# A change to a kernel

A Trainium2 kernel in Tile. Each change is traced through the code before it is run; then its result is given, and at the end why.

## The inputs

From the reference program:

~~~python
D_MODEL = 1024
BATCH = 1
SEQ = 512
DEPTH = 2
DEC_BATCH = 8
DEC_SEQ = 8
PAST_LEN = 2048
PAGE_SIZE = 128
N_META = 16
D_FF = 2816
SSD_HEADS = 8
SSD_HEAD_DIM = 64
SSD_INNER = SSD_HEADS * SSD_HEAD_DIM
SSD_GROUPS = 2
SSD_STATE = 64
SSD_CONV = 4
SSD_CONV_DIM = SSD_INNER + 2 * SSD_GROUPS * SSD_STATE
CHUNK = 128
SB_HEADS = 8
SB_HEAD_DIM = 64
SB_WIDTH = SB_HEADS * SB_HEAD_DIM
BLOCK_Q = 128
D_MIX = SSD_INNER + SB_WIDTH
IN_COLS = SSD_INNER + SSD_CONV_DIM + SSD_HEADS + 3 * SB_WIDTH
EPS = 1e-6
kernel_name = 'hymba_ssd_stickbreaking_macaron_step'
~~~

The reference program's inputs, by name, type and shape:

~~~text
x_prompt: float32 [1, 512, 1024]
x_sample: float32 [8, 8, 1024]
cache_k: float32 [2, 160, 128, 8, 64]
cache_v: float32 [2, 160, 128, 8, 64]
state_ssm: float32 [2, 8, 8, 64, 64]
state_conv: float32 [2, 8, 3, 768]
page_table: int32 [8, 16]
meta_tokens: float32 [16, 1024]
norm_ffn1: float32 [2, 1024]
ffn1_w_gu: float32 [2, 1024, 5632]
ffn1_w_down: float32 [2, 2816, 1024]
norm_mix: float32 [2, 1024]
w_in: float32 [2, 1024, 2824]
conv_w: float32 [2, 4, 768]
conv_b: float32 [2, 768]
dt_bias: float32 [2, 8]
A_log: float32 [2, 8]
D_skip: float32 [2, 8]
ssd_norm: float32 [2, 512]
q_norm: float32 [2, 64]
k_norm: float32 [2, 64]
sb_bias: float32 [2, 8]
sb_out_norm: float32 [2, 512]
w_out: float32 [2, 1024, 1024]
norm_ffn2: float32 [2, 1024]
ffn2_w_gu: float32 [2, 1024, 5632]
ffn2_w_down: float32 [2, 2816, 1024]
~~~

## The kernel

This version passes the check below. Parts that the changes do not touch are left out, as marked.

~~~python
from contextlib import ExitStack, contextmanager, nullcontext
import numpy as np
import concourse.bass as bass
import concourse.tile as tile
from concourse import mybir
F32 = mybir.dt.float32
F32R = mybir.dt.float32r
BF16 = mybir.dt.bfloat16
I32 = mybir.dt.int32
AF = mybir.ActivationFunctionType
ALU = mybir.AluOpType
PSUM = bass.MemoryType.PSUM
DRAM = bass.MemoryType.DRAM
D = 1024
KD = 8
DFF = 2816
NTOK = 592
NPHYS = 160
BIG = -30000.0
FAR = -1e20
CHUNKS = [(0, 16), (16, 128), (144, 128), (272, 128), (400, 128), (528, 64)]
def const_arrays():
# ... lines 23 to 31 left out
    same = q64[:, None] // 8 == q64[None, :] // 8
# ... lines 33 to 38 left out
    sm = np.zeros((128, 8))
# ... lines 40 to 53 left out
    same = q64[:, None] // 8 == q64[None, :] // 8
# ... lines 55 to 72 left out
def pack(d):
    off, o = {}, 0
    for k, v in d.items():
        off[k] = (o, v.shape[1])
        o += v.shape[1]
    return off, np.ascontiguousarray(np.concatenate(list(d.values()), 1))
ORDER = "dts conv k z scan kfin vout P0-8 P8-10 P10-12 mix newk tail kout xload".split()
PRI = {"gemm": 508, "scan": 0, "kfin": 1140, "newk": 2458, "dts": 0, "gemm:k": 0, "gemm:conv": 199, "gemm:wo": 693, "tail": 799, "gemm:z": 1391}
UNIT = {
# ... lines 82 to 88 left out
class Kern:
    def __init__(self, tc, ctx, I, O, CA, CM):
        self.tc, self.nc, self.I, self.O = tc, tc.nc, I, O
        self.CA, self.CM = CA, CM
        pool = lambda name, bufs, **kw: ctx.enter_context(tc.tile_pool(name=name, bufs=bufs, **kw))
        self.cp = pool("cp", 1)
        self.ap = pool("ap", 14)
        self.xp = pool("xp", 1)
        self.hp_ = pool("xh", 16)
        self.wp = pool("wp", 3)
        self.tp = pool("tp", 6)
        self.kv = pool("kv", 2)
        self.sm = pool("sm", 2)
# ... lines 102 to 107 left out
    def cst(self, shape, name, dt=F32):
        return self.cp.tile(shape, dt, name=name)
    def act(self, name, shape=None, dt=F32):
        return self.ap.tile(shape or [128, NTOK], dt, name=name, tag="a")
    def tmp(self, name, shape=None, dt=F32):
        return self.tp.tile(shape or [128, 620], dt, name=name, tag="t")
    XTAGS = ["dec", "dec", "hx", "hx", "e2", "xd", "xe", "yt"]
    def hidden(self, name):
        self.nh = (getattr(self, "nh", 0) + 1) % 16
        if self.nh < 2:
            return self.kv.tile([128, NTOK], F32R, name=name, tag="kn", bufs=6)
        return self.ap.tile([128, NTOK], F32R, name=name, tag="a")
    def ssd(self, name, shape, tag=None):
        tag = tag or name
        return self.xp.tile(shape, F32, name=name, tag=tag, bufs=self.XTAGS.count(tag))
    def xtiles(self):
        self.X = [self.xp.tile([128, NTOK], F32, name=f"x{k}", tag=t, bufs=self.XTAGS.count(t))
                  for k, t in enumerate(self.XTAGS)]
    def half(self, name, dt=F32R, shape=None):
        return self.hp_.tile(shape or [128, NTOK], dt, name=name, tag="xh")
    def small(self, name, shape, dt=F32, bufs=None):
        return self.sm.tile(shape, dt, name=name, tag=name, bufs=bufs)
    WIDE, NARROW, PAST = ("g", "pm", "g", "pm", "g", "sc"), ("g",), ("sc", "pw", "po")
    def bank(self, name, shape=None, cycle=None):
        cycle = cycle or self.cycle
        self.turn += 1
        tag = cycle[self.turn % len(cycle)]
        pool = {"g": self.pg, "pm": self.pm}.get(tag, self.pq)
        return pool.tile(shape or [128, 512], F32, name=name, tag=tag)
    def pair(self, name, cycle=None):
        return [self.bank(f"{name}{h}", None, cycle) for h in range(2)]
    def own(self, tag, shape):
        return self.pq.tile(shape, F32, name=tag, tag=tag)
    def mis(self, shape, name="mis"):
        return self.pm.tile(shape, F32, name=name, tag="pm")
    @contextmanager
    def together(self, after=()):
        self.grp, self.after = [], list(after)
        yield
        g, self.grp = self.grp, None
        sync, order = (mybir.DependencyInfo(c, mybir.DependencyReason.DATA)
# ... lines 149 to 151 left out
        for i in made[self.seen:]:
            for o in i.outs:
                ap = getattr(o, "bass_ap", None)
                if ap is not None and i.name not in names:
                    self.writers.setdefault(ap.tensor.name, []).append(i.name)
        self.seen = len(made)
        first = g[0]
        of = lambda i: [a.bass_ap.tensor.name for a in i.ins if getattr(a, "bass_ap", None) is not None]
        own = set(of(first))
        need = [w for t in dict.fromkeys(t for i in g[1:] for t in of(i)) if t not in own for w in self.writers.get(t, [])[-8:]]
        for w in dict.fromkeys(need):
            self.tc.add_manual_dep(first, w, sync, reason="together")
        for i in self.after:
            self.tc.add_manual_dep(first, i.name, order, reason="together")
        for x, y in zip(g, g[1:]):
            self.tc.add_manual_dep(y, x.name, order, reason="together")
    def mm(self, *a, **k):
        if not self.grp:
            i = self.nc.tensor.matmul(*a, **k).ins
        else:
            with self.tc.high_priority(100000):
                i = self.nc.tensor.matmul(*a, **k).ins
        if self.grp is not None:
            self.grp.append(i)
        return i
    def cols(self, c0, n):
        self.c0, self.n = c0, n
        self.c1 = c0 + 2 * n
    def hv(self, t):
        return t[:, self.c0:self.c1].rearrange("p (a n) -> p a n", a=2)
    def each(self, ps, t):
        tv = self.hv(t)
        return [(ps[h][:, 0:self.n], tv[:, h, :]) for h in range(2)]
    def times_r(self, ps, t, P=128):
        tv, rv = self.hv(t), self.hv(self.R)
        for h in range(2):
            self.nc.vector.tensor_tensor(tv[0:P, h, :], ps[h][0:P, 0:self.n], rv[0:P, h, :], ALU.mult)
    def setup(self):
        nc, I = self.nc, self.I
# ... lines 191 to 210 left out
        nc, I = self.nc, self.I
# ... lines 212 to 228 left out
    def setup_rest(self):
        nc, I = self.nc, self.I
# ... lines 231 to 248 left out
        nc.vector.tensor_copy(d2[0:8, 0:128].rearrange("p (h d) -> p h d", h=2),
                              dk[0:8, 0:2].unsqueeze(2).to_broadcast([8, 2, 64]))
        dpt = self.mis([128, 8], "dpt")
        nc.tensor.transpose(dpt, d2[0:8, 0:128], self.ident[0:8, 0:8])
        self.dcol = self.cst([128, 8], "dcol")
        nc.vector.tensor_copy(self.dcol, dpt)
        self.hp = self.cst([128, 48], "hp")
        for i, nm in enumerate(("dt_bias", "A_log", "sb_bias")):
            nc.sync.dma_start(self.hp[:, i * 16:(i + 1) * 16],
                              I[nm].rearrange("l h -> (l h)").partition_broadcast(128))
# ... lines 259 to 287 left out
        nc.vector.tensor_copy(vf, ptv)
        nc.vector.tensor_scalar(kf, kf, 128.0, self.c_koff, ALU.mult, ALU.add)
        nc.vector.tensor_scalar(vf, vf, 128.0, self.c_voff, ALU.mult, ALU.add)
        nc.vector.tensor_scalar(kf, kf, 0.5, None, ALU.mult)
        nc.vector.tensor_scalar(vf, vf, 0.5, None, ALU.mult)
        self.kidx, self.vidx = [], []
        for l in range(2):
            ki = self.cst([128, 8, 8], f"ki{l}", I32)
            nc.vector.scalar_tensor_tensor(ki, kf.unsqueeze(2).to_broadcast([128, 8, 8]), float(l * NPHYS * 64),
                                           self.c_kt16[:, 0:8].unsqueeze(1).to_broadcast([128, 8, 8]),
                                           ALU.add, ALU.add)
            vi = self.cst([128, 32, 2], f"vi{l}", I32)
            nc.vector.scalar_tensor_tensor(vi, vf.unsqueeze(2).to_broadcast([128, 32, 2]), float(l * NPHYS * 64),
                                           self.c_kt16[:, 0:2].unsqueeze(1).to_broadcast([128, 32, 2]),
                                           ALU.add, ALU.add)
            self.kidx.append(ki)
            self.vidx.append(vi)
# ... lines 305 to 321 left out
    def pcl(self, nm, l, k):
        c, per = self.pcol[nm]
        c += l * per + k
        return self.par[:, c:c + 1]
    def load_x(self):
        nc, I = self.nc, self.I
        self.xtiles()
        src = [(I["meta_tokens"], 16, 0)]
        xp = I["x_prompt"][0]
# ... lines 331 to 333 left out
        toks = [(self.kv.tile([128, 1024], F32, name="xt", tag="kn", bufs=6), n, c) for _, n, c in src]
# ... lines 335 to 339 left out
        for k in range(KD):
            ps = self.pair("xps")
            for t, n, c in toks:
                o = ps[0][:, c:c + n] if c < 400 else ps[1][:, c - 400:c - 400 + n]
                nc.tensor.transpose(o, t[0:n, k * 128:k * 128 + 128], self.ident[0:n, 0:n])
            nc.vector.tensor_copy(self.X[k][:, 0:400], ps[0][:, 0:400])
            nc.scalar.activation(self.X[k][:, 400:592], ps[1][:, 0:192], AF.Copy)
            if k == 0:
                self.split0 = self.split(self.raw0, 4, 0)
            self.norm_tile(k, "norm_ffn1", 0, nc.gpsimd if k in (1, 3, 5) else nc.vector,
                           None if k % 2 else nc.gpsimd)
    def store_y(self, h):
        nc = self.nc
        for b in range(5):
            n = 128 if b < 4 else 64
            c = 16 + 128 * b
            ps = self.bank("yps", None, self.PAST)
            for k in range(4):
                nc.tensor.transpose(ps[0:n, k * 128:k * 128 + 128], self.X[4 * h + k][:, c:c + n], self.ident)
            dst = self.O["y_prompt"][0, b * 128:(b + 1) * 128, :] if b < 4 else \
                self.O["y_sample"].rearrange("b t d -> (b t) d")
            y = self.tmp("y", [128, 512])
            if b % 2:
                nc.scalar.activation(y[0:n, :], ps[0:n, :], AF.Copy)
            else:
                nc.vector.tensor_copy(y[0:n, :], ps[0:n, :])
            nc.sync.dma_start(dst[:, h * 512:(h + 1) * 512], y[0:n, :])
    def split_f(self, src, k):
        nc = self.nc
        a, b = self.c0, self.c1
        self.XH[k], self.XL[k] = self.half("mh"), self.half("ml")
        nc.scalar.activation(self.XH[k][:, a:b], src[:, a:b], AF.Copy)
        nc.vector.tensor_tensor(self.XL[k][:, a:b], src[:, a:b], self.XH[k][:, a:b].bitcast(F32), ALU.subtract)
    def norm_tile(self, k, nm, l, eng=None, sqeng=None):
        nc = self.nc
        a, b = self.c0, self.c1
        x = self.X[k]
        gain = self.pcl(nm, l, k)
        self.XH[k], self.XL[k] = self.half("xh"), self.half("xl")
        nc.scalar.activation(self.XH[k][:, a:b], x[:, a:b], AF.Copy, scale=gain)
        nc.vector.scalar_tensor_tensor(self.XL[k][:, a:b], x[:, a:b], gain, self.XH[k][:, a:b].bitcast(F32),
                                       ALU.mult, ALU.subtract)
        sq = self.tmp("sq")
        if sqeng:
            sqeng.tensor_tensor(sq[:, a:b], x[:, a:b], x[:, a:b], ALU.mult)
        else:
            nc.scalar.activation(sq[:, a:b], x[:, a:b], AF.Square)
        if k == 0:
            self.acc = sq
        elif k == KD - 1:
            self.sq = sq
        else:
            (eng or nc.vector).tensor_tensor(self.acc[:, a:b], self.acc[:, a:b], sq[:, a:b], ALU.add)
    def groups(self):
        return [self.c0 + 128 * i for i in range(4)] + [self.c1 - 128]
    def sums(self, A, B, x, w, t, sel):
        n = self.c1 - self.c0 - 512
        for p, c, m in ((A, self.c0, 512), (B, self.c0 + 512, n)):
            self.nc.tensor.matmul(p[w * x:w * x + w, 0:m], sel, t[:, c:c + m], start=True, stop=True)
            yield
    def by_token(self, A, B, wait):
        nc = self.nc
        n = self.c1 - self.c0
        s = self.tmp("sums")
        nc.scalar.activation(s[:, 0:512], A, AF.Copy)
        nc.scalar.activation(s[:, 512:n], B[:, 0:n - 512], AF.Copy)
        for _ in range(wait):
            yield
        for i in range(4):
            nc.tensor.transpose(A[:, 128 * i:128 * i + 128], s[:, 128 * i:128 * i + 128], self.ident)
            yield
        nc.tensor.transpose(B, s[:, n - 128:n], self.ident)
        yield
    def tok(self, nm, dt=F32, n=8, bufs=1):
        return self.small(nm, [128, 5, 8], dt, bufs)[:, :, 0:n]
    def gather_sums(self, A, B, n, w):
        nc = self.nc
        v = self.tok("rv", n=n)
        pA, pB = A.rearrange("p (g c) -> p g c", c=128), B.unsqueeze(1)
        for p, o in ((pA, v[:, 0:4]), (pB, v[:, 4:5])):
            if w:
                u = p[:, :, ::w]
                k = 128 // w
                s = self.tok("rs", n=4)[:, 0:p.shape[1]]
                nc.vector.tensor_copy(s[:, :, 0:k], u)
                while k > n:
                    k //= 2
                    d = o if k == n else s[:, :, 0:k]
                    nc.vector.tensor_tensor(d, s[:, :, 0:2 * k:2], s[:, :, 1:2 * k:2], ALU.add)
            else:
                nc.vector.tensor_copy(o.rearrange("p g (m u) -> p g m u", u=2),
                                      p.rearrange("p g (m c) -> p g m c", c=32)[:, :, :, 0:2])
        return v
    def rsqrt(self, v, n, inv):
        nc = self.nc
        y, w, hi, lo = self.tok("ry", n=n), self.tok("rw", n=n), self.tok("rhi", F32R, n), self.tok("rlo", F32R, n)
        nc.vector.tensor_scalar(v, v, inv, 1e-6, ALU.mult, ALU.add)
        nc.vector.tensor_scalar(y.bitcast(I32), v.bitcast(I32), -0.5, float(0x5f3759df), ALU.mult, ALU.add)
        for _ in range(3):
            nc.vector.tensor_tensor(w, y, y, ALU.mult)
            nc.vector.scalar_tensor_tensor(w, w, -0.5, v, ALU.mult, ALU.mult)
            nc.vector.scalar_tensor_tensor(y, w, 1.5, y, ALU.add, ALU.mult)
        nc.vector.tensor_copy(hi, y)
        nc.vector.tensor_tensor(lo, y, hi.bitcast(F32), ALU.subtract)
        return y, (hi, lo, y)
    def spread(self, out, r, i, j, w):
        n = 128 // w
        parts, one = (r[0:2], self.identr) if w == 1 else (r[2:3], self.ident)
        for x, part in enumerate(parts):
            for u in range(w):
                self.mm(out[n * u:n * u + n], part[:, i, j + u:j + u + 1].to_broadcast([128, n]), one,
                        start=(x == 0), stop=(x == len(parts) - 1), skip_group_check=True)
            yield
    def spread_all(self, r, j, w, A, B):
        for i in range(4):
            yield from self.spread(A[:, 128 * i:128 * i + 128], r, i, j, w)
        yield from self.spread(B, r, 4, j, w)
    def both(self, A, B, t):
        a, b = self.c0, self.c1
        return [(A, t[:, a:a + 512]), (B[:, 128 - (b - a - 512):128], t[:, a + 512:b])]
    def factor(self, squares, inv, wait):
        nc = self.nc
        R = self.R = self.cp.tile([128, NTOK], F32, name="R", tag="R")
        rt = self.rt = self.small("rt", [128, 5, 1], bufs=1)
        def flow():
            for _ in range(wait[0]):
                yield
            A, B = self.own("po", [128, 512]), self.own("pw", [128, 128])
            w = 128 // len(squares)
            for x, s in enumerate(squares):
                yield from self.sums(A, B, x, w, s, self.c_ones.to_broadcast([128, w]))
            yield from self.by_token(A, B, wait[1])
            y, r = self.rsqrt(self.gather_sums(A, B, 1, w), 1, inv)
            nc.vector.tensor_copy(rt, y)
            for _ in range(wait[2]):
                yield
            yield from self.spread_all(r, 0, 1, A, B)
            for p, o in self.both(A, B, R):
                nc.scalar.activation(o, p, AF.Copy)
            self.hold = False
        self.hold = True
        self.flows.append(flow())
    def norm_end(self):
        self.factor([self.acc, self.sq], 1.0 / D, (8, 0, 20))
        self.acc = self.sq = None
    def raw(self, src, r0, nk, c0, ncol):
        t = self.wp.tile([128, 4, 256], F32, name="raw", tag="raw", bufs=3)
        self.nc.sync.dma_start(t[:, 0:nk, 0:ncol],
                               src[r0:r0 + nk * 128, c0:c0 + ncol].rearrange("(k p) c -> p k c", p=128))
        return t
    def split(self, t, nk, j):
        nc = self.nc
        hi = self.wp.tile([128, 4, 128], F32R, name="whi", tag="whi", bufs=3)
        lo = self.wp.tile([128, 4, 128], F32R, name="wlo", tag="wlo", bufs=3)
        s = t[:, 0:nk, j * 128:(j + 1) * 128]
        nc.scalar.activation(hi[:, 0:nk], s, AF.Copy)
        nc.vector.tensor_tensor(lo[:, 0:nk], s, hi[:, 0:nk].bitcast(F32), ALU.subtract)
        return hi, lo
    def mm3(self, ps, hi, lo, nk, XH, XL, first, last):
        nc = self.nc
        for h in range(2):
            for k in range(nk):
                for i, (w, x) in enumerate(((hi, XH[k]), (hi, XL[k]), (lo, XH[k]))):
                    nc.tensor.matmul(ps[h][:, 0:self.n], w[:, k, :], self.hv(x)[:, h, :],
                                     start=(first and k == 0 and i == 0),
                                     stop=(last and k == nk - 1 and i == 2))
                    self.step()
    def step(self):
        for f in list(self.flows):
            if next(f, self) is self:
                self.flows.remove(f)
    def drain(self):
        while self.flows:
            self.step()
    def ahead(self, what=None, unit=None):
        if not self.p0:
            return nullcontext()
        now = self.tc.cur_priority - self.p0
        u = UNIT.get(f"{what or self.gn}{unit}") if unit is not None else None
        if u is not None:
            return self.tc.high_priority(now - u)
        if what and unit is not None:
            return nullcontext()
        d = PRI.get(what) if what else PRI.get("gemm:" + self.gn, PRI["gemm"])
        return nullcontext() if d is None else self.tc.high_priority(max(0, now - d))
    def gemm(self, src, r0, nk, c0, XH, XL, done, wide=2):
        kcs = []
        k = 0
        while k < nk:
            n = min(4, nk - k)
            kcs.append((k, n))
            k += n
        raws = {}
# ... lines 533 to 536 left out
        def part(k, n, m, ps):
            if k not in raws:
                raws[k] = self.raw0 or self.raw(src, r0 + k * 128, n, c0, wide * 128)
                self.raw0 = None
            with self.ahead(None, base + m):
                hi, lo = self.split0 or self.split(raws[k], n, m)
                self.split0 = None
            self.mm3(ps, hi, lo, n, XH[k:], XL[k:], k == 0, k + n == nk)
        wait = self.wait_done
        for m in range(wide):
            ps = self.pair("g")
            for k, n in kcs:
                part(k, n, m, ps)
            wait.append((done, m, ps))
            if not self.hold:
                with self.ahead(None, base + m):
                    for f, i, p in wait:
                        f(i, p)
                wait.clear()
    def ffn(self, wgu, wdn, after, between=None):
        nc = self.nc
        a, b = self.c0, self.c1
        R = self.R
        XH, XL = list(self.XH), list(self.XL)
        for j0, nj in ((0, 8), (8, 8), (16, 6)):
            HH, HL, gs = [], [], []
            def gate(m, ps):
                g = self.tmp("gs")
                self.times_r(ps, g)
                nc.scalar.activation(g[:, a:b], g[:, a:b], AF.Silu)
                gs.append(g)
            def up(m, ps):
                u = self.tmp("us")
                self.times_r(ps, u)
                nc.vector.tensor_tensor(u[:, a:b], u[:, a:b], gs.pop(0)[:, a:b], ALU.mult)
                hh, hl = self.hidden("hh"), self.hidden("hl")
                nc.scalar.activation(hh[:, a:b], u[:, a:b], AF.Copy)
                nc.vector.tensor_tensor(hl[:, a:b], u[:, a:b], hh[:, a:b].bitcast(F32), ALU.subtract)
                HH.append(hh)
                HL.append(hl)
# ... lines 577 to 580 left out
            for mp in range(4):
                def down(mi, ps):
                    x = self.X[2 * mp + mi]
                    for p, v in self.each(ps, x):
                        nc.vector.scalar_tensor_tensor(v, p, 0.5, v, ALU.mult, ALU.add)
                    if j0 == 16:
                        after(2 * mp + mi)
# ... lines 588 to 590 left out
    def mixer(self, l):
        nc, I, O = self.nc, self.I, self.O
        win = I["w_in"][l]
        R = self.R
        XH, XL = list(self.XH), list(self.XL)
        spill = self.dr.tile([KD, 128, NTOK], F32, name=f"spill{l}")
# ... lines 597 to 599 left out
        S = {}
# ... lines 601 to 607 left out
        OT = q
        c0 = self.c0, self.n
        c1 = (16, 288) if l == 1 else c0
        def heads_k():
            S["k"] = self.heads(win, 1800, "k")
        def gate():
            self.cols(*c1)
            self.gate_in(win)
            self.cols(*c0)
        def mix():
            self.cols(*c1)
            self.gates()
            self.mix_ssd()
            self.cols(*c0)
        def xload():
            self.xtiles()
            for k in range(KD):
                nc.sync.dma_start(self.X[k], spill[k])
        steps = {"dts": lambda: self.dts(win), "conv": lambda: self.conv(win), "scan": self.scan,
                 "k": heads_k, "z": gate,
                 "kfin": lambda: self.head_norm(S["k"], "k_norm", ("g",)), "vout": self.v_out,
                 "mix": mix, "kout": lambda: self.k_out(S["k"]), "xload": xload,
                 "tail": lambda: self.prompt_tail(q, S["k"]), "newk": lambda: self.new_keys(q, S["k"])}
        for st in ORDER:
            self.gn = st
            with self.ahead(st if st[0] != "P" else "prompt"):
                if st[0] == "P":
                    self.prompt_attn(q, S["k"], OT, *[int(x) for x in st[1:].split("-")])
                else:
                    steps[st]()
        self.gn = "wo"
        self.cols(*c1)
        wo = I["w_out"][l]
        def odone(m, ps):
            x = self.X[m]
            for p, v in self.each(ps, x):
                nc.vector.tensor_tensor(v, p, v, ALU.add)
        MH, ML = list(self.XH), list(self.XL)
        for mp in range(4):
            self.gemm(wo, 0, 4, mp * 256, MH, ML, lambda m, ps: odone(2 * mp + m, ps))
        nc.vector.tensor_tensor(self.oP, self.oP, self.tn, ALU.mult)
        nc.vector.tensor_tensor(self.oP, self.oP, self.on, ALU.add)
        for m in range(4):
            nc.vector.tensor_copy(OT[m][:, 512:528], self.tail[:, m, :])
            nc.vector.tensor_copy(OT[m][:, 528:592], self.oP[:, m, :])
        self.p0 = None
        self.cycle = self.WIDE
        self.mix_sb(OT)
        MH, ML = list(self.XH), list(self.XL)
        def last(m, ps):
            t = self.tmp("ot")
            self.times_r(ps, t)
            x = self.X[m]
            a, b = self.c0, self.c1
            nc.vector.tensor_tensor(x[:, a:b], x[:, a:b], t[:, a:b], ALU.add)
            self.norm_tile(m, "norm_ffn2", l, nc.gpsimd)
        for mp in range(4):
            self.gemm(wo, 512, 4, mp * 256, MH[4:], ML[4:], lambda m, ps, mp=mp: last(2 * mp + m, ps))
        self.norm_end()
    def queries(self, win):
        nc, l = self.nc, self.l
        q = []
        g = self.pcl("q_norm", l, 0)
        A, B = self.own("sc", [128, 512]), self.own("pw", [128, 512])
        wait = (0, 16, 20)
        def flow(m, s):
            for _ in range(wait[0]):
                yield
            yield from self.sums(A, B, m, 32, s, self.c_half)
            if m < 3:
                return
            yield from self.by_token(A, B[:, 0:128], wait[1])
            v = self.gather_sums(A, B[:, 0:128], 8, 0)
            rt2 = self.tok("rt2", n=1)
            nc.vector.tensor_tensor(rt2, self.rt, self.rt, ALU.mult)
            nc.vector.tensor_tensor(v, v, rt2.to_broadcast([128, 5, 8]), ALU.mult)
            y, r = self.rsqrt(v, 8, 1.0 / 64)
            self.r8, self.nr8 = (self.small(n, [128, 5, 8], bufs=1) for n in ("r8", "nr8"))
            for _ in range(wait[2]):
                yield
            hb = B.rearrange("p (m t) -> p m t", m=4)
            for i in range(4):
                yield from self.spread(hb[:, i], r, 4, 2 * i, 2)
            nc.vector.tensor_scalar(self.r8, y, 0.125, None, ALU.mult)
            nc.vector.tensor_scalar(self.nr8, y, -0.125, None, ALU.mult)
            self.qs, self.qt = self.small("qs", [128, 4, 64], bufs=1), self.small("qt", [128, 4, 32], bufs=1)
            for i in range(4):
                nc.vector.tensor_tensor(self.qs[:, i], q[i][:, 528:592], hb[:, i, 64:128], ALU.mult)
            qd = self.dr.tile([128, 256], F32, name=f"qd{l}")
            nc.sync.dma_start(qd, self.qs.rearrange("p m t -> p (m t)"))
            self.rep = self.cp.tile([128, 4, 4, 64], F32, name="rep", tag="rep")
            for a in range(4):
                nc.sync.dma_start(self.rep[32 * a:32 * a + 32].rearrange("p b m t -> p b (m t)"),
                                  qd.rearrange("(b p) x -> p b x", p=32))
            for i in range(4):
                nc.vector.tensor_tensor(self.qt[:, i], q[i][:, 496:528], hb[:, i, 32:64], ALU.mult)
        def done(m, ps):
            t, s = self.act("q"), self.tmp("hsq")
            for (p, v), (_, w), h in zip(self.each(ps, t), self.each(ps, s), range(2)):
                nc.scalar.activation(w, p, AF.Square)
                nc.vector.scalar_tensor_tensor(v, p, g, self.hv(self.R)[:, h, :], ALU.mult, ALU.mult)
            q.append(t)
            self.flows.append(flow(len(q) - 1, s))
        for p in range(2):
            self.gemm(win, 0, 8, 1288 + p * 256, self.XH, self.XL, done)
        return q
    def heads(self, win, c0, nm):
        T = []
        def done(m, ps):
            t = self.act(nm)
            self.times_r(ps, t)
            T.append(t)
        for p in range(2):
            self.gemm(win, 0, 8, c0 + p * 256, self.XH, self.XL, done)
        return T
    def head_norm(self, T, gain, cycle):
        nc = self.nc
        A, B = self.bank("ss", None, cycle), self.bank("ss", None, cycle)
        a, b = self.c0, self.c1
        run = lambda g: [None for _ in g]
        for m, t in enumerate(T):
            s = self.tmp("hsq")
            nc.scalar.activation(s[:, a:b], t[:, a:b], AF.Square)
            run(self.sums(A, B, m, 32, s, self.c_half))
        run(self.by_token(A, B[:, 0:128], 0))
        _, r = self.rsqrt(self.gather_sums(A, B[:, 0:128], 8, 0), 8, 1.0 / 64)
        g = self.pcl(gain, self.l, 0)
        B = self.bank("hb", [128, 4, 128], cycle)
        for m in range(4):
            A = self.bank("hb", None, cycle)
            with self.together():
                run(self.spread_all(r, 2 * m, 2, A, B[:, m]))
            for p, v in self.both(A, B[:, m], T[m]):
                nc.vector.scalar_tensor_tensor(v, v, g, p, ALU.mult, ALU.mult)
    def tok_major(self, tiles, c, n, out):
        nc = self.nc
        ps = self.bank("tm")
        for m in range(4):
            nc.tensor.transpose(ps[0:n, m * 128:(m + 1) * 128], tiles[m][:, c:c + n], self.ident)
        nc.scalar.activation(out[0:n, :], ps[0:n, :], AF.Copy)
    def kv_dst(self, nm, b):
        if b < 5:
            n = 128 if b < 4 else 16
            return self.O[nm + "_prompt"][self.l, 0, b * 128:b * 128 + n].rearrange("t h d -> t (h d)"), b * 128, n
        return self.O[nm + "_sample"][self.l].rearrange("b t h d -> (b t) (h d)"), 528, 64
    def k_out(self, k):
        for b in range(6):
            dst, c, n = self.kv_dst("k", b)
            t = self.tmp("ko", [128, 512])
            self.tok_major(k, c, n, t)
            self.nc.sync.dma_start(dst, t[0:n, :])
    def values(self, win):
        nc, l = self.nc, self.l
        ps = [self.bank("v") for _ in range(5)]
        for kp in range(4):
            t = self.wp.tile([128, 4, 256], F32, name="raw", tag="raw", bufs=3)
            tv = t.rearrange("p a b -> p (a b)").rearrange("p (k c) -> p k c", k=2)
            nc.sync.dma_start(tv, win[kp * 256:kp * 256 + 256, 2312:2824].rearrange("(k p) c -> p k c", p=128))
            for u in range(2):
                k = 2 * kp + u
                hi, lo = self.split(t[:, 2 * u:2 * u + 2].rearrange("p a b -> p (a b)").rearrange("p (x c) -> p x c", c=128), 4, 0)
                for i, (w, x) in enumerate(((hi, self.XH[k]), (hi, self.XL[k]), (lo, self.XH[k]))):
                    for c, t0 in enumerate(self.groups()):
                        nc.tensor.matmul(ps[c], x[:, t0:t0 + 128], w.rearrange("p x c -> p (x c)"), start=(k == 0 and i == 0),
                                         stop=(k == 7 and i == 2))
                        self.step()
        self.vd = self.dr.tile([NTOK, 512], F32, name=f"vd{l}")
        for c in range(5):
# ... lines 776 to 781 left out
            for b in (c,) if c < 4 else (4, 5):
                dst, t0, n = self.kv_dst("v", b)
                r = t0 - self.groups()[c]
                nc.sync.dma_start(dst, v[r:r + n])
    def v_out(self):
        self.V = []
        for b in range(6):
            _, t0, n = self.kv_dst("v", b)
            t = self.half("vk", F32, [128, 512])
            self.nc.sync.dma_start(t[0:n, :], self.vd[t0:t0 + n])
            self.V.append(t)
    def conv(self, win):
        nc, R, l, I, O = self.nc, self.R, self.l, self.I, self.O
# ... lines 795 to 805 left out
        def done(m, ps):
            j = len(self.XC)
            u = self.tmp("u")
            nc.vector.memset(u[:, 0:3], 0.0)
# ... lines 810 to 820 left out
            for t in range(1, 4):
                nc.vector.scalar_tensor_tensor(acc[:, 0:616], u[:, t:t + 616], w[t], acc[:, 0:616],
                                               ALU.mult, ALU.add)
            nc.scalar.activation(u[:, 0:616], acc[:, 0:616], AF.Sigmoid)
            xc = self.act("xc")
# ... lines 826 to 840 left out
    def dts(self, win):
# ... lines 842 to 852 left out
        for k in range(KD):
            for i, x in enumerate((self.XH[k], self.XL[k])):
                for h in range(2):
                    nc.tensor.matmul(ps[h][0:40, 0:self.n], wt[k // 4][:, k % 4, :], self.hv(x)[:, h, :],
# ... lines 857 to 860 left out
        nc.vector.memset(pt, 0.0)
        for c, (t0, L) in enumerate(CHUNKS):
            nc.tensor.matmul(pt[0:L, c, :], df[0:40, t0:t0 + L], self.c_dsel[0:40, :], start=True, stop=True)
        sm = lambda n: self.small(n, [128, 6, 8], bufs=1)
        x, e, t, t2, p, self.dt, self.dA = (sm(n) for n in ("dx", "de", "dtn", "dt2", "dp", "dtv", "dA"))
        bc = lambda a: a.unsqueeze(1).to_broadcast([128, 6, 8])
        nc.vector.tensor_tensor(x, pt, bc(self.hp[:, l * 8:l * 8 + 8]), ALU.add)
        nc.vector.scalar_tensor_tensor(e, x, -1.0, x, ALU.mult, ALU.max)
        nc.scalar.activation(e, e, AF.Exp, scale=-1.0)
        nc.vector.tensor_scalar(t, e, 2.0, None, ALU.add)
        nc.vector.reciprocal(t, t)
        nc.vector.tensor_tensor(t, t, e, ALU.mult)
        nc.vector.tensor_tensor(t2, t, t, ALU.mult)
        nc.vector.tensor_scalar(p, t2, 1.0 / 15, None, ALU.mult)
        for c in (13, 11, 9, 7, 5, 3):
            nc.vector.scalar_tensor_tensor(p, p, 1.0 / c, t2, ALU.add, ALU.mult)
        nc.vector.scalar_tensor_tensor(p, p, 1.0, t, ALU.add, ALU.mult)
        nc.vector.tensor_scalar(x, x, 0.0, None, ALU.max)
        nc.vector.scalar_tensor_tensor(self.dt, p, 2.0, x, ALU.mult, ALU.add)
        nc.vector.tensor_tensor(self.dA, self.dt, bc(self.nA[:, l * 8:l * 8 + 8]), ALU.mult)
        self.dAr = [self.small(n, [128, 6, 8], F32R, bufs=1) for n in ("dAh", "dAl")]
        nc.vector.tensor_copy(self.dAr[0], self.dA)
        nc.vector.tensor_tensor(self.dAr[1], self.dA, self.dAr[0].bitcast(F32), ALU.subtract)
    def scan(self):
        nc, l, I, O = self.nc, self.l, self.I, self.O
        hT = self.small("hT", [128, 256], bufs=1)
        for c, (t0, L) in enumerate(CHUNKS):
            with self.ahead("scan", c):
                self.chunk(c, t0, L, hT)
            if c == 4:
                ps = self.mis([128, 2, 128], "hps")
# ... lines 892 to 899 left out
    def chunk(self, c, t0, L, hT):
        nc, l, I, O = self.nc, self.l, self.I, self.O
        XC = self.XC
# ... lines 903 to 913 left out
        else:
            nc.tensor.matmul(pc[:, 8:16], self.c_ones[0:L].to_broadcast([L, 128]), dA, start=True, stop=True)
        csn = self.small("csn", [128, 8])
        te = self.small("te", [128, 8])
        nc.vector.tensor_scalar(csn[0:L], pc[0:L, 0:8], -1.0, None, ALU.mult)
        nc.vector.tensor_tensor(te[0:L], pc[0:L, 8:16], csn[0:L], ALU.add)
        nc.scalar.activation(te[0:L], te[0:L], AF.Exp)
        if not smp:
# ... lines 922 to 924 left out
        if c > 0:
            pe = self.mis([128, 4, 128], "pe")
            with self.together():
                for j in range(4):
                    for u in range(2):
                        self.mm(pe[64 * u:64 * u + 64, j, 0:L], self.dA[0:L, c, 2 * j + u:2 * j + u + 1].to_broadcast([L, 64]),
                                tri, start=True, stop=True, skip_group_check=True)
            nc.scalar.activation(E2[:, :, 0:L], pe[:, :, 0:L], AF.Exp)
        dec = []
        for g in range(2):
            pd = self.mis([128, 4, L], "pd")
            nc.tensor.matmul(pd[0:L], self.m_id[0:L, 0:L], msk.unsqueeze(1).to_broadcast([L, 4, L]), start=True, stop=False)
            for h in range(4):
                for x, d in enumerate(self.dAr):
                    nc.tensor.matmul(pd[0:L, h, :], d[0:L, c, 4 * g + h:4 * g + h + 1].to_broadcast([L, L]), trir,
                                     start=False, stop=(h == 3 and x == 1))
            d = self.ssd("dec", [128, 4, L])
# ... lines 942 to 945 left out
        for g in range(2):
            nc.scalar.copy(cb[64 * g:64 * g + 64, g, 0:L], XC[5][64 * g:64 * g + 64, t0:t0 + L])
        pS = self.mis([128, 2, L], "pS")
        nc.tensor.matmul(pS[0:L], XC[4][:, t0:t0 + L], cb[:, :, 0:L], start=True, stop=True)
        for g in range(2):
            nc.vector.tensor_tensor(dec[g][0:L], dec[g][0:L], pS[0:L, g, :].unsqueeze(1).to_broadcast([L, 4, L]), ALU.mult)
        px = self.mis([128, 8, 64], "px")
        for j in range(4):
            nc.tensor.transpose(px[0:L, 2 * j:2 * j + 2, :].rearrange("p a d -> p (a d)"), XC[j][:, t0:t0 + L], self.ident)
        xd = self.ssd("xd", [128, 8, 64])
        nc.vector.tensor_tensor(xd[0:L], px[0:L], dt.unsqueeze(2).to_broadcast([L, 8, 64]), ALU.mult)
        xe = self.ssd("xe", [128, 8, 64])
        nc.vector.tensor_tensor(xe[0:L], xd[0:L], te[0:L].unsqueeze(2).to_broadcast([L, 8, 64]), ALU.mult)
        nc.tensor.transpose(pB[0:L, :], XC[4][:, t0:t0 + L], self.ident)
        bt = self.small("bt", [128, 128], bufs=1)
        nc.vector.tensor_copy(bt[0:L], pB[0:L])
# ... lines 962 to 977 left out
        elif not smp:
            nc.vector.tensor_tensor(yt[:, :, 0:L], yt[:, :, 0:L], pY[:, :, 0:L], ALU.add)
        else:
            yt = self.ssd("yt", [128, 4, 128])
# ... lines 982 to 984 left out
            nc.vector.tensor_tensor(gb(E2), pg(pO), gb(E2), ALU.mult)
            nc.vector.tensor_tensor(yt[:, :, 0:L], yt[:, :, 0:L], E2[:, :, 0:L], ALU.add)
        if not smp:
            pt2 = self.mis([128, 256], "pst")
# ... lines 989 to 994 left out
            else:
                for g in range(2):
                    hg = hT[64 * g:64 * g + 64, :].rearrange("p (h d) -> p h d", h=4)
                    nc.vector.tensor_tensor(hg, hg, cd[64 * g:64 * g + 64, 4 * g:4 * g + 4].unsqueeze(2).to_broadcast([64, 4, 64]), ALU.mult)
                nc.vector.tensor_tensor(hT, hT, pt2, ALU.add)
        for j in range(4):
            nc.vector.scalar_tensor_tensor(XC[j][:, t0:t0 + L], XC[j][:, t0:t0 + L], self.dcol[:, 4 * l + j:4 * l + j + 1],
                                           yt[:, j, 0:L], ALU.mult, ALU.add)
    def sample_state(self, pO, cb, E2, bt, xe):
        nc, l, I, O = self.nc, self.l, self.I, self.O
        bm = []
        for g in range(2):
            t = self.ssd("bm", [64, 8, 64], "dec")
            nc.vector.tensor_tensor(t, bt[0:64, 64 * g:64 * g + 64].unsqueeze(1).to_broadcast([64, 8, 64]),
                                    self.c_seqm[0:64, :].unsqueeze(2).to_broadcast([64, 8, 64]), ALU.mult)
            bm.append(t)
        Ev = E2.rearrange("p (g b) t -> p b g t", g=2)
        for s2 in range(4):
# ... lines 1013 to 1017 left out
            for s in range(2):
                t0 = 8 * (2 * s2 + s)
                ph = self.mis([128, 2, 128], "ph")
                for b in range(2):
# ... lines 1022 to 1024 left out
                for b in range(2):
                    nc.tensor.matmul(pO[:, b, :, t0:t0 + 8], hs[:, b, :], cb[:, :, t0:t0 + 8], start=True, stop=True)
            pq = self.mis([128, 4, 2, 64], "pq")
            with self.together():
# ... lines 1029 to 1031 left out
            for s in range(2):
                t0 = 8 * (2 * s2 + s)
                cde = Ev[:, :, :, t0 + 7]
                nc.vector.tensor_tensor(H0[:, s], H0[:, s], cde.unsqueeze(3).to_broadcast([128, 2, 2, 64]), ALU.mult)
                nc.vector.tensor_tensor(H0[:, s], H0[:, s], pq[:, :, s, :].rearrange("p (g b) n -> p b g n", g=2), ALU.add)
                dst = O["ssm_sample"][l, 2 * s2 + s].rearrange("(g b a) p n -> (a p) g b n", g=2, b=2)
                for g in range(2):
                    nc.sync.dma_start(dst[:, g], H0[:, s, :, g, :])
    def normed(self, tiles, groups, gains, inv, k0):
        nc = self.nc
        a, b, n = self.c0, self.c1, self.n
        ng = len(groups)
        A, B = self.mis([128, 512], "gs"), self.mis([128, 128], "gs")
        run = lambda g: [None for _ in g]
        for m in range(4):
            s = self.tmp("gsq")
            nc.scalar.activation(s[:, a:b], tiles[m][:, a:b], AF.Square)
            run(self.sums(A, B, m, 32, s, self.c_ones.to_broadcast([128, 32])))
        run(self.by_token(A, B, 0))
        _, r = self.rsqrt(self.gather_sums(A, B, ng, 32), ng, inv)
        for g, grp in enumerate(groups):
            A, B = self.mis([128, 512], "gb"), self.mis([128, 128], "gb")
# ... lines 1054 to 1059 left out
    def gate_in(self, win):
        nc = self.nc
        a, b = self.c0, self.c1
        self.zd = self.dr.tile([4, 128, NTOK], F32, name=f"zd{self.l}")
        n = [0]
        def done(m, ps):
            z, s = self.tmp("zi"), self.tmp("zsg")
            self.times_r(ps, z)
            nc.scalar.activation(s[:, a:b], z[:, a:b], AF.Sigmoid)
            nc.vector.tensor_tensor(z[:, a:b], z[:, a:b], s[:, a:b], ALU.mult)
            nc.sync.dma_start(self.zd[n[0]][:, a:b], z[:, a:b])
            n[0] += 1
        for p in range(2):
            self.gemm(win, 0, 8, p * 256, self.XH, self.XL, done)
    def gates(self):
        nc = self.nc
        a, b = self.c0, self.c1
        for m in range(4):
            y = self.XC[m]
            z = self.tmp("z", [128, NTOK])
            nc.sync.dma_start(z[:, a:b], self.zd[m][:, a:b])
            nc.vector.tensor_tensor(y[:, a:b], y[:, a:b], z[:, a:b], ALU.mult)
    def mix_ssd(self):
        self.normed(self.XC, [(0, 1), (2, 3)], lambda m: self.pcl("ssd_norm", self.l, m), 1.0 / 256, 0)
    def mix_sb(self, OT):
        nc = self.nc
        a, b, n = self.c0, self.c1, self.n
        sq = []
        for m, t in enumerate(OT):
            gain = self.pcl("sb_out_norm", self.l, m)
            self.XH[4 + m], self.XL[4 + m] = self.half("mh"), self.half("ml")
# ... lines 1091 to 1097 left out
    def sigmoids(self, be, st, z, bias, nbias):
        nc = self.nc
        nc.scalar.activation(be, z, AF.Sigmoid, scale=0.125, bias=bias)
        nc.scalar.activation(st, z, AF.Sigmoid, scale=-0.125, bias=nbias)
    def stay(self, st, rows, a, b):
        sv = st[0:rows, a + 1:b][:, ::-1]
        self.nc.vector.tensor_tensor_scan(sv, sv, self.zero[0:rows].to_broadcast([rows, b - a - 1]), 1.0, ALU.mult, ALU.add)
    def prompt_attn(self, q, k, OT, i0, i1):
        for i in range(i0, i1):
            with self.ahead("prompt", i):
                rest = self.pair_blocks(q, k, OT, i // 3, ((3,), (2, 0), (1,))[i % 3], i)
            if i > i0:
                with self.ahead("prompt", i - 1):
                    todo()
            todo = rest
        with self.ahead("prompt", i1 - 1):
            todo()
    def pair_blocks(self, q, k, OT, m, blocks, i):
# ... lines 1116 to 1131 left out
        be = []
# ... lines 1133 to 1143 left out
        def rest():
            wt = []
            for hp in range(2):
# ... lines 1147 to 1149 left out
                w = self.kv.tile([128, 512], F32, name="wp", tag="wp", bufs=2)
# ... lines 1151 to 1164 left out
    def prompt_tail(self, q, k):
        nc, l, V = self.nc, self.l, self.V
        self.tail = self.small("tail", [128, 4, 16], bufs=1)
        for hp in range(2):
# ... lines 1169 to 1187 left out
            wt = self.kv.tile([128, 512], F32, name="wp", tag="wp", bufs=2)
# ... lines 1189 to 1203 left out
    def new_keys(self, q, k):
# ... lines 1205 to 1208 left out
        for hp in range(2):
            z = self.bank("zn", [64, 4, 64], ("pm",))
            r0 = 64 * hp
            nc.tensor.matmul(z, self.m_id[r0:r0 + 64, r0:r0 + 64],
                             self.m_n8s[r0:r0 + 64, :].unsqueeze(1).to_broadcast([64, 4, 64]),
                             start=True, stop=False, skip_group_check=True)
            with self.together():
                for m in range(4):
                    self.mm(z[:, m, :], self.qs[r0:r0 + 64, m, :], k[m][r0:r0 + 64, 528:592],
                            start=False, stop=(m == 3), skip_group_check=True)
            nc.vector.tensor_tensor(zv[:, hp], z, bv[:, hp].unsqueeze(2).to_broadcast([64, 4, 64]), ALU.add)
        be = self.act("ben", [64, 8, 64])
        st = self.act("stn", [64, 8, 64])
        nc.scalar.activation(be, zs, AF.Sigmoid, scale=0.125)
        nc.scalar.activation(st, zs, AF.Sigmoid, scale=-0.125)
        for h in range(8):
            sv = st[:, h, 1:64][:, ::-1]
            nc.vector.tensor_tensor_scan(sv, sv, self.zero[0:64].to_broadcast([64, 63]), 1.0, ALU.mult, ALU.add)
        nc.vector.tensor_tensor(be[:, :, 0:63], be[:, :, 0:63], st[:, :, 1:64], ALU.mult)
        tot = self.small("totn", [64, 8], bufs=1)
        nc.vector.tensor_tensor(tot, st[:, :, 0], st[:, :, 1], ALU.mult)
        tb = self.act("tb", [64, 8, 64])
        nc.vector.tensor_copy(tb, tot.unsqueeze(2).to_broadcast([64, 8, 64]))
        pt = self.bank("ptn", [128, 4, 64], ("pm",))
        for m in range(4):
# ... lines 1234 to 1236 left out
        self.on = self.small("on", [128, 4, 64], bufs=1)
# ... lines 1238 to 1241 left out
        wt = self.kv.tile([128, 512], F32, name="wp", tag="wp", bufs=2)
# ... lines 1243 to 1250 left out
    def past(self):
        self.oP = self.cp.tile([128, 4, 64], F32, name="oP", tag="oP")
# ... lines 1253 to 1263 left out
    def past_scores(self, s):
# ... lines 1265 to 1269 left out
        be = [self.kv.tile([128, 512], F32, name="pbe", tag="pb", bufs=4) for _ in range(2)]
        st = [self.kv.tile([128, 512], F32, name="pst", tag="pb", bufs=4) for _ in range(2)]
        for half in range(2):
            sc = self.own("sc", [128, 2, 256])
            for tb in range(2):
                kns, kts = [], []
                for u in range(2):
                    kn = self.kv.tile([128, 1024], F32, name="kn", tag="kn", bufs=6)
# ... lines 1278 to 1281 left out
                for quad in range(2):
                    kt = self.kv.tile([128, 4, 8, 32], F32, name="kt", tag="kt")
# ... lines 1284 to 1300 left out
    def past_weights(self, s, be, st):
# ... lines 1302 to 1317 left out
        for quad in range(2):
# ... lines 1319 to 1324 left out
            wt = self.kv.tile([128, 4, 16, 8], F32, name="wt", tag="wt")
# ... lines 1326 to 1329 left out
    def past_values(self, s, wts):
        nc, l = self.nc, self.l
        po = self.own("po", [128, 512])
        for e in range(2):
            for a2 in range(2):
                vs = []
                for a in (2 * a2, 2 * a2 + 1):
                    v = self.kv.tile([128, 2, 512], F32, name="v", tag="kn", bufs=6)
# ... lines 1338 to 1351 left out
        nc.vector.tensor_tensor(ob.rearrange("p (h d) -> p h d", h=4), po[:, 0:256].rearrange("p (h d) -> p h d", h=4),
                                self.c_mko.unsqueeze(2).to_broadcast([128, 4, 64]), ALU.mult)
        pf = po[:, 256:288].rearrange("p (i u q) -> p i u q", i=2, u=2)
        for i in range(2):
            nc.tensor.matmul(pf[:, i], ob[:, i * 128:(i + 1) * 128], self.c_sel16, start=True, stop=True)
        nc.vector.tensor_copy(self.oP[:, :, 8 * s:8 * s + 8].rearrange("p (u i) q -> p i u q", u=2), pf)
    def run(self):
        I = self.I
# ... lines 1360 to 1370 left out
_INS = ["x_prompt", "x_sample", "cache_k", "cache_v", "state_ssm", "state_conv", "page_table", "meta_tokens",
# ... lines 1372 to 1374 left out
_OUTS = [("y_prompt", (1, 512, 1024)), ("y_sample", (8, 8, 1024)), ("k_prompt", (2, 1, 528, 8, 64)),
# ... lines 1376 to 1378 left out
def build(nc, inputs):
    arrays, I, O = {}, {}, {}
    CA, CM = pack(const_arrays()), pack(mask_arrays())
    given = {k: np.ascontiguousarray(inputs[k]) for k in _INS}
    given["c_const"], given["c_mask"] = CA[1], CM[1]
    for name, a in given.items():
        arrays["in_" + name] = a
        I[name] = nc.dram_tensor("in_" + name, a.shape, mybir.dt.from_np(a.dtype), kind="ExternalInput").ap()
    for name, shape in _OUTS:
        O[name] = nc.dram_tensor("out_" + name, shape, F32, kind="ExternalOutput").ap()
    with tile.TileContext(nc, schedule_with_timeline_sim=True) as tc:
        with ExitStack() as ctx:
            Kern(tc, ctx, I, O, CA, CM).run()
    return arrays
def kernel(**inputs):
    import concourse.bacc as bacc
    from concourse.bass_utils import run_bass_kernel_spmd
    nc = bacc.Bacc("TRN2", target_bir_lowering=False, num_devices=1)
    arrays = build(nc, inputs)
    r = run_bass_kernel_spmd(nc, [arrays], core_ids=[0])
    return tuple(r.results[0]["out_" + name] for name, _ in _OUTS)
~~~

## The check

Each version is built for the chip and then run in the instruction-level simulator with its race detector on. The run must end, and the outputs must be finite and agree with the reference within bounds. A version can fail by a data race, a semaphore race, a deadlock, NaN or inf, wrong values, a read of memory that it has not written, or a refusal by the build. The simulator fills memory that was never written with NaN and refuses most reads of bytes that still belong to an earlier tile. Tile gives a tile its slot at its first write; tiles of one tag take their slots in the order in which the code first writes them, while other ready work may be reordered; a deadlock over slots is found when the kernel is built. The race detector takes semaphore waits and drains, with what follows from them, as order. Queue order serves between TensorE's matmuls and transposes, except in the row-tile case below; on another engine it does not order a compute instruction's write after an earlier compute instruction's read, whatever the distance. It also counts as data races, when nothing orders them, two engines on one PSUM bank and 32-partition quadrant, reads included; two matmuls from different row tiles of one tiling mode into one bank and quadrant; and two Pool instructions in which different Q7 cores both read or both write the same 16 partitions, the cores being counted from each operand's start partition. A wait on an engine's compute instruction covers its earlier compute instructions. Most reads of SBUF or PSUM bytes last written under another tensor's name are refused, padding included.

## Change 1, to the kernel above

~~~diff
--- before.py
+++ after.py
@@ -397,6 +397,11 @@
         for p, c, m in ((A, self.c0, 512), (B, self.c0 + 512, n)):
             self.nc.tensor.matmul(p[w * x:w * x + w, 0:m], sel, t[:, c:c + m], start=True, stop=True)
             yield
+    def token_sums(self, out, squares, sel):
+        for i, t0 in enumerate(self.groups()):
+            for x, t in enumerate(squares):
+                self.nc.tensor.matmul(out[:, i], t[:, t0:t0 + 128], sel, start=(x == 0), stop=(x == len(squares) - 1))
+                yield
     def by_token(self, A, B, wait):
         nc = self.nc
         n = self.c1 - self.c0
@@ -433,7 +438,8 @@
     def rsqrt(self, v, n, inv):
         nc = self.nc
         y, w, hi, lo = self.tok("ry", n=n), self.tok("rw", n=n), self.tok("rhi", F32R, n), self.tok("rlo", F32R, n)
-        nc.vector.tensor_scalar(v, v, inv, 1e-6, ALU.mult, ALU.add)
+        s, v = v, self.tok("rv", n=n)
+        nc.vector.tensor_scalar(v, s, inv, 1e-6, ALU.mult, ALU.add)
         nc.vector.tensor_scalar(y.bitcast(I32), v.bitcast(I32), -0.5, float(0x5f3759df), ALU.mult, ALU.add)
         for _ in range(3):
             nc.vector.tensor_tensor(w, y, y, ALU.mult)
@@ -465,11 +471,9 @@
             for _ in range(wait[0]):
                 yield
             A, B = self.own("po", [128, 512]), self.own("pw", [128, 128])
-            w = 128 // len(squares)
-            for x, s in enumerate(squares):
-                yield from self.sums(A, B, x, w, s, self.c_ones.to_broadcast([128, w]))
-            yield from self.by_token(A, B, wait[1])
-            y, r = self.rsqrt(self.gather_sums(A, B, 1, w), 1, inv)
+            P = B[:, 0:5].unsqueeze(2)
+            yield from self.token_sums(P, squares, self.c_ones)
+            y, r = self.rsqrt(P, 1, inv)
             nc.vector.tensor_copy(rt, y)
             for _ in range(wait[2]):
                 yield
@@ -673,14 +677,13 @@
         def flow(m, s):
             for _ in range(wait[0]):
                 yield
-            yield from self.sums(A, B, m, 32, s, self.c_half)
+            P = A[:, 0:40].rearrange("p (g h) -> p g h", g=5)
+            yield from self.token_sums(P[:, :, 2 * m:2 * m + 2], [s], self.c_half[:, 0:2])
             if m < 3:
                 return
-            yield from self.by_token(A, B[:, 0:128], wait[1])
-            v = self.gather_sums(A, B[:, 0:128], 8, 0)
-            rt2 = self.tok("rt2", n=1)
+            rt2, v = self.tok("rt2", n=1), self.tok("rq")
             nc.vector.tensor_tensor(rt2, self.rt, self.rt, ALU.mult)
-            nc.vector.tensor_tensor(v, v, rt2.to_broadcast([128, 5, 8]), ALU.mult)
+            nc.vector.tensor_tensor(v, P, rt2.to_broadcast([128, 5, 8]), ALU.mult)
             y, r = self.rsqrt(v, 8, 1.0 / 64)
             self.r8, self.nr8 = (self.small(n, [128, 5, 8], bufs=1) for n in ("r8", "nr8"))
             for _ in range(wait[2]):
~~~

### Trace

1. The diff, hunk by hunk.
 - Adds `token_sums(out, squares, sel)`: five groups from `groups()`, square slices as stationary operand, `sel` as moving operand, output columns `out[:, i]`.
 - `rsqrt`: renames its input to `s`, takes a new tile `v = self.tok("rv", n=n)` (pool `sm`, tag `rv`), and reads `s` in the first `tensor_scalar`.
 - `factor`: drops `sums`, `by_token` and `gather_sums`; uses `P = B[:, 0:5].unsqueeze(2)` in bank `pw` and passes this PSUM view to `rsqrt`. `A` (`po`) is now first written in `spread_all`.
 - `queries`: `P` is columns 0..39 of `A` (`sc`). Flow m writes columns 2m, 2m+1 of each group. `by_token` and `gather_sums` go. A new tag `rq` appears, and `B` (`pw`) is first written by `spread`.

2. Shapes in `token_sums`. With c0=0 and n=296, `groups()` gives 0, 128, 256, 384, 464. The stationary operand is `t[:, t0:t0+128]`, [128,128]. `c_ones` is broadcast elsewhere from [128,1], so out is [128,1]; `c_half[:, 0:2]` gives [128,2]. The old `gather_sums` with w=0 kept columns 0:2 of each 32, so the same two head halves are kept. The last old transpose took s[:, n-128:n], again 464..591. The values match.

3. Do the start flags in one bank destroy sums? In `factor` called from `norm_end`, with two squares, i=0 runs x=0 (start), x=1 (stop), then i=1 starts. The Trainium skill's PSUM page says `first_mm` clears bits and leaves data, so the finished column 0 survives while column 1 is overwritten and added to. No group is open when another starts within the bank. In `queries` each matmul is start and stop at once. This closes.

4. Is `P` complete before the read? Flow m=3 reads after its five yields. Flows 0 to 2 stand earlier in the list and are appended no later. `step()` advances all of them in lockstep, so even flows appended together have traced their five matmuls by flow 3's sixth `next`. The read is recorded after all the writers.

5. Does the length of the factor flow disturb `hold`? In `norm_end`'s call, the old yields were 8+4+0+5+20+10 = 47, so step 48 ended the flow. The new ones are 8+10+20+10 = 48, so step 49 does. One output tile of `mm3` with nk=8 has 2·(2·4·3) = 48 steps, so the first tile's `done` now moves to after the second tile. Does that lock the accumulator banks? The evacuation of tile 0 needs R, which needs `po`, `pw` and the squares, none of them from tile 1. Tile 1 may wait for a bank, but nothing in tile 0 waits for tile 1. The pool sizes are in left-out lines, yet no cycle follows from the printed dependencies.

6. The late first writes of `po` and of `pw` in `queries`: can another tile of the tag slip in between? Factor's `B` is first written in its own flow before `hold` is cleared, and the query flows start after that. Past work needs `self.rep`, made after `hb` is written. The start of the past flow is in left-out lines, but its input comes after `B`. Nothing printed fails here.

7. Engine legality. In `rsqrt` from `factor`, `tensor_scalar` has one PSUM input and an SBUF output, fp32. In `queries`, `tensor_tensor(v, P, rt2...)` has one PSUM input and one SBUF input. Both are allowed for VectorE.

8. The tag `rv` in `rsqrt`. `tok(self, nm, dt=F32, n=8, bufs=1)` calls `self.small(nm, [128, 5, 8], dt, bufs)`, which makes `self.sm.tile(shape, dt, name=name, tag=name, bufs=bufs)`. Tag `rv` therefore has one slot. Who supplies `s` at each call?
 - `factor`: `s` is the PSUM view P. The new `rv` tile waits only for an earlier `rv`, whose readers are earlier instructions.
 - `queries`: `s` is tag `rq`, distinct from `rv`. Closed too.
 - `head_norm`: `self.rsqrt(self.gather_sums(A, B[:, 0:128], 8, 0), 8, 1.0 / 64)`. `gather_sums` still opens with `v = self.tok("rv", n=n)` and writes it by `tensor_copy`. That is tile rv#1, in slot 0.
 - `normed`: `self.rsqrt(self.gather_sums(A, B, ng, 32), ng, inv)`, the same pattern.

9. Follow `head_norm`. rv#1 holds slot 0 after the `tensor_copy` into `o`. In `rsqrt`, `s, v = v, self.tok("rv", n=n)` makes rv#2, which has no slot until its first write. That first write is `nc.vector.tensor_scalar(v, s, inv, 1e-6, ...)`, which also reads rv#1. The slot of rv#1 is released only after all its accessors, and this instruction is one of them. So the instruction waits for the slot, and the slot waits for the instruction. Could scheduling order help? No: both ends are one instruction and the tag has one slot. The old code wrote `v` in place, on the same tile.

10. Is the path reached? `ORDER` contains `kfin`, mapped to `self.head_norm(S["k"], "k_norm", ("g",))`, and `mix` calls `mix_ssd`, which calls `self.normed`. Both lie in each layer's `mixer`. The cycle is therefore certain, with no dependence on timing.

11. Weighing. The bank, flag and flow-order questions close on the printed lines, and the operands are legal. The self-dependence on the single `rv` slot, first in `head_norm` and then in `normed`, holds on every schedule and is met while the kernel is built, before any simulated value or race. The forecast is a deadlock over slots.

Verdict before the run: it deadlocks (chance of passing: 4 in 100).

### Result

The version deadlocked.

~~~text
DeadlockException: Deadlock detected!
Tile raw_10289 (needed by I-10290, InstDMACopy from kernel.py::491) is waiting for a slot of tag 'raw' (without tag= or offset=, a tile's tag is its name) of pool 'wp' (bufs=3); all of that tag's slots are held by raw_10055, raw_10121, raw_10187.
Tile whi_10089 (needed by I-10091, InstActivation from kernel.py::499) is waiting for a slot of tag 'whi' (without tag= or offset=, a tile's tag is its name) of pool 'wp' (bufs=3); all of that tag's slots are held by whi_10023, whi_10057, whi_9991.
Tile rv_9061 (needed by I-9062, InstTensorScalarPtr from kernel.py::442) is waiting for a slot of tag 'rv' (without tag= or offset=, a tile's tag is its name) of pool 'sm' (bufs=1); all of that tag's slots are held by rv_9054.
Tile rs_9694 (needed by I-9695, InstTensorCopy from kernel.py::429) is waiting for a slot of tag 'rs' (without tag= or offset=, a tile's tag is its name) of pool 'sm' (bufs=1); all of that tag's slots are held by rs_9691.
Tile h0_23585 (needed by I-23586, InstDMACopy from kernel.py::1020) is waiting for a slot of tag 'hx' of pool 'xp' (bufs=2); all of that tag's slots are held by x2_9973, x3_9974.
If the tiles on a line above must be live at the same time, raise bufs= for their tag or give some of them another tag.
  line 1400, in kernel: arrays = build(nc, inputs)
  line 1392, in build: with tile.TileContext(nc, schedule_with_timeline_sim=True) as tc:
~~~

## Trying a fix

Step 9 found it: rv_9061, needed by I-9062 at line 442, is the second `rv` tile, and rv_9054 is the first, holding the only slot. Swapping tags `rv` and `rq` between `rsqrt` and `queries` separates input from output for every caller.

~~~diff
--- before.py
+++ after.py
@@ -439,5 +439,5 @@
         nc = self.nc
         y, w, hi, lo = self.tok("ry", n=n), self.tok("rw", n=n), self.tok("rhi", F32R, n), self.tok("rlo", F32R, n)
-        s, v = v, self.tok("rv", n=n)
+        s, v = v, self.tok("rq", n=n)
         nc.vector.tensor_scalar(v, s, inv, 1e-6, ALU.mult, ALU.add)
         nc.vector.tensor_scalar(y.bitcast(I32), v.bitcast(I32), -0.5, float(0x5f3759df), ALU.mult, ALU.add)
@@ -682,5 +682,5 @@
             if m < 3:
                 return
-            rt2, v = self.tok("rt2", n=1), self.tok("rq")
+            rt2, v = self.tok("rt2", n=1), self.tok("rv")
             nc.vector.tensor_tensor(rt2, self.rt, self.rt, ALU.mult)
             nc.vector.tensor_tensor(v, P, rt2.to_broadcast([128, 5, 8]), ALU.mult)
~~~

`gather_sums` and `queries` now supply `rv`, `factor` supplies PSUM, and `rsqrt` always writes `rq`, so no instruction waits for its own input's slot. No tag or byte is added. The remaining risk is a fault behind the first: in `norm_end`'s call `hold` now ends at step 49 instead of 48, and accumulator pool sizes and the start of the past flow are unprinted. The printed dependencies show no cycle there, so a pass is likelier. Chance of passing: 75 in 100.

The patched version passed the check.

The pass confirms that the slot cycle is gone for all `rsqrt` callers and that the build finds no second deadlock; the patched version was not run on a chip. The patch cures the fault: source and result now have separate slots, with no ordering edge written by hand. It keeps the whole of change 1 and adds no tag. The doubts about left-out pool sizes and the past flow brought no fault.

## Why change 1 failed

The rule is that an instruction which reads one tile and makes the first write of another needs a slot for each at the same time, so two slots where both tiles have one tag. That tag `rv` had only one follows from `bufs=1` in `tok` and from the message; the rest is the stated slot behaviour. Before the change `rsqrt` wrote `v` in place, so its first `tensor_scalar` asked for no new `rv` slot.

On a chip. The build stops while the instructions are being ordered, so no program exists and nothing reaches a chip.

The trace in hindsight. The forecast was right, and steps 8 and 9 decided it: step 8 separated the safe callers from `head_norm` and `normed`, and step 9 closed the cycle. The recount in step 5 holds against the printed yields. Step 6 rested partly on the left-out past flow. Because the patched version keeps the reused banks and the late first writes of `po` and `pw`, its run settles those doubts for the build and the simulator.

To carry over. When an in-place operation is changed to write a new tile, check every caller for a source that already has the same tag, and count the slots: source and destination of one instruction need two slots or two tags.
